# A change to a kernel

A Trainium2 kernel in Tile for eight cores. Each change is traced through the code before it is run; then its result is given, and at the end why.

## The inputs

From the reference program:

~~~python
D_MODEL = 1024
BATCH = 1
SEQ = 1024
DEPTH = 1
CHUNK = 64
N_META = 16
EPS = 1e-6
NEG = -1e30
ML_HEADS = 4
ML_DQK = 128
ML_DV = 256
ML_CONV = 4
GATE_CAP = 15.0
RT_HEADS = 4
RT_DQK = 128
RT_DV = 256
ROPE_BASE = 10000.0
D_MIX = ML_HEADS * ML_DV + RT_HEADS * RT_DV
COLUMN_SIZES = (
    ML_HEADS * ML_DQK,
    ML_HEADS * ML_DQK,
    ML_HEADS * ML_DV,
    ML_HEADS * ML_DV,
    ML_HEADS,
    ML_HEADS,
    RT_HEADS * RT_DQK,
    RT_HEADS * RT_DQK,
    RT_HEADS * RT_DV,
    RT_HEADS * RT_DV,
)
D_IN = sum(COLUMN_SIZES)
D_FF = 2816
FFN_CONV = 3
kernel_name = "hymba_mlstm_retention_convffn"
_drawn_inputs = setup_float32
def setup_float32(seed: int = 0) -> dict:
    key = jax.random.key(0)
    ks = jax.random.split(key, 20)
    f32 = jnp.float32
    nrm = lambda k, s, sc: jax.random.normal(k, s, f32) * sc
    return {
        "x": nrm(ks[0], (BATCH, SEQ, D_MODEL), 1.0),
        "meta_tokens": nrm(ks[1], (N_META, D_MODEL), 1.0),
        "norm_mix_g": 1.0 + nrm(ks[2], (DEPTH, D_MODEL), 0.02),
        "w_in": nrm(ks[3], (DEPTH, D_MODEL, D_IN), D_MODEL ** -0.5),
        "ml_conv_w": nrm(ks[4], (DEPTH, ML_CONV, 2 * ML_HEADS * ML_DQK), ML_CONV ** -0.5),
        "ml_b_i": nrm(ks[5], (DEPTH, ML_HEADS), 0.1),
        "ml_b_f": jnp.linspace(3.0, 6.0, ML_HEADS, dtype=f32)[None, :] + nrm(ks[6], (DEPTH, ML_HEADS), 0.1),
        "ml_norm_g": 1.0 + nrm(ks[7], (DEPTH, ML_HEADS * ML_DV), 0.02),
        "rt_norm_g": 1.0 + nrm(ks[8], (DEPTH, RT_HEADS * RT_DV), 0.02),
        "w_out": nrm(ks[9], (DEPTH, D_MIX, D_MODEL), D_MIX ** -0.5),
        "norm_ffn_g": 1.0 + nrm(ks[10], (DEPTH, D_MODEL), 0.02),
        "w_up": nrm(ks[11], (DEPTH, D_MODEL, D_FF), D_MODEL ** -0.5),
        "w_gate": nrm(ks[12], (DEPTH, D_MODEL, D_FF), D_MODEL ** -0.5),
        "ffn_conv_w": nrm(ks[13], (DEPTH, FFN_CONV, D_FF), FFN_CONV ** -0.5),
        "w_down": nrm(ks[14], (DEPTH, D_FF, D_MODEL), D_FF ** -0.5),
        "norm_final_g": 1.0 + nrm(ks[15], (D_MODEL,), 0.02),
    }
def setup_float32(seed=0):
    import zlib
    import numpy as np
    out = dict(_drawn_inputs(seed))
    spreads = {}
    factors = {'ml_b_i': 64.0,
     'ml_norm_g': 81.505,
     'rt_norm_g': 77.357,
     'norm_ffn_g': 12.533,
     'norm_final_g': 23.495}
    for name, (base, spread) in spreads.items():
        noise = np.random.default_rng([zlib.crc32(name.encode()), seed]).standard_normal(out[name].shape)
        drawn = base * np.exp(spread * noise) if base else spread * noise
        out[name] = __import__('jax').numpy.asarray(drawn.astype(out[name].dtype))
    for name, factor in factors.items():
        out[name] = (out[name] * factor).astype(out[name].dtype)
    return out
def setup_inputs():
    return {k: jnp.asarray(v).astype(jnp.bfloat16) for k, v in setup_float32(0).items()}
~~~

## The kernel

This version passes the check below. Parts that the changes do not touch are left out, as marked.

~~~python
import numpy as np
import ml_dtypes
import concourse.bass as bass
import concourse.tile as tile
from concourse import mybir
BF = mybir.dt.bfloat16
F32 = mybir.dt.float32
ACT = mybir.ActivationFunctionType
OP = mybir.AluOpType
AX = mybir.AxisListType
ALL = ("core_a", "core_b", "hbm")
GROUPS = [list(range(8))]
NEG = -1e30
EPS = 1e-6
T = 1040
def input_shard_spec():
    return {
        "w_up": (None, None, ALL),
        "w_gate": (None, None, ALL),
        "ffn_conv_w": (None, None, ALL),
    }
PC = {}
def _percore():
    cols = [("oh", 8), ("c15f", 9), ("addli", 9), ("ftab", 9), ("lgtab", 9), ("f", 1), ("f1", 1),
            ("fh", 1), ("f1h", 1), ("fe", 1), ("d3", 8)]
    n = 0
    for k, w in cols:
        PC[k] = (n, n + w)
        n += w
    tab = np.zeros((8, 128, n), np.float32)
    valid = np.ones((128, 9), np.float32)
    valid[16:, 0] = 0.0
    for c in range(8):
        f = 1.0 if c < 4 else 0.0
        h = c % 4
        def put(k, v):
            a, b = PC[k]
            tab[c, :, a:b] = v
        oh = np.zeros(8)
        oh[h] = 1
        oh[4 + h] = 1
        put("oh", oh)
        put("c15f", 15.0 * f * valid)
        put("addli", np.where(valid > 0, 0.0, NEG))
        put("ftab", f * valid)
        lg = np.log1p(-np.exp2(-(5.0 + h)))
        put("lgtab", (1 - f) * lg * valid)
        put("f", f)
        put("f1", 1 - f)
        put("fh", 0.5 * f)
        put("f1h", 0.5 * (1 - f))
        put("fe", f * 1e-3)
        d3 = np.zeros(8)
        d3[3] = d3[7] = 1 - f
        put("d3", d3)
    return tab
def _rope():
    d = 128
    inv = (10000.0 ** (-np.arange(0, d, 2, dtype=np.float64) / d))
    pos = np.arange(T) + 48.0
    ang = pos[None, :] * inv[:, None]
    tab = np.zeros((2, 128, 2, T), np.float32)
    tab[0, :, 0, :] = 0.5
    tab[1, :, 0, :] = np.concatenate([np.cos(ang)] * 2, 0)
    tab[1, :, 1, :] = np.concatenate([np.sin(ang)] * 2, 0)
    return tab.astype(ml_dtypes.bfloat16)
def _cbf():
    ident = np.eye(128)
    P = np.zeros((128, 128))
    for m in range(64):
# ... lines 71 to 73 left out
    E = np.zeros((128, 9, 128))
# ... lines 75 to 79 left out
def _cf32():
    tri = (np.arange(128)[:, None] <= np.arange(128)[None, :]).astype(np.float32)
    return np.concatenate([tri, np.eye(128), np.ones((128, 128))], 1).astype(np.float32)
def kernel(tc, ins, outs):
    nc = tc.nc
    out = outs[0]
    V, S, G, PE, SY = nc.vector, nc.scalar, nc.gpsimd, nc.tensor, nc.sync
    MM = PE.matmul
    pctab = _percore()
    d_pc = nc.inline_tensor(pctab, name="c_pc")
    d_rope = nc.inline_tensor(_rope(), name="c_rope")
    d_cb = nc.inline_tensor(_cbf(), name="c_bf")
    d_cf = nc.inline_tensor(_cf32(), name="c_f32")
    NPC = pctab.shape[2]
    pid = nc.partition_id()
# ... lines 95 to 97 left out
    offvo = head * 256 + isrt * 3080
# ... lines 99 to 101 left out
    with contextlib.ExitStack() as es:
        cp = es.enter_context(tc.sbuf_pool(name="const", bufs=1))
        ep_cm = tc.sbuf_pool(name="early", bufs=1)
        ep = ep_cm.__enter__()
        wk_cm = tc.sbuf_pool(name="worke", bufs=2)
        wk = wk_cm.__enter__()
        pst = es.enter_context(tc.psum_pool(name="pst", bufs=1))
        pmm = es.enter_context(tc.psum_pool(name="pmm", bufs=3))
        pgp = es.enter_context(tc.psum_pool(name="pgp", bufs=1))
        pat = es.enter_context(tc.psum_pool(name="pat", bufs=3))
        misc = pgp.tile([128, 512], F32, name="misc")
        mpos = [0]
        def mcol(n):
            a = mpos[0]
            mpos[0] += n
            assert mpos[0] <= 512
            return misc[:, a:a + n]
        def ptp(shape, dt=BF):
            return pst.tile(shape, dt, name="tp", tag="tp")
        def pab(shape):
            return pat.tile(shape, BF, name="atb", tag="at")
        def pm(shape):
            return pmm.tile(shape, F32, name="mm", tag="mm")
        def pa(shape):
            return pat.tile(shape, F32, name="at", tag="at")
        xm = ep.tile([16, 1024], BF, name="xm")
        xb = [ep.tile([128, 1024], BF, name=f"xb{i}") for i in range(8)]
        wvo = ep.tile([128, 8, 512], BF, name="wvo")
        wqk = ep.tile([128, 8, 256], BF, name="wqk")
        wg = ep.tile([128, 8, 8], BF, name="wg")
        g1 = cp.tile([128, 8], BF, name="g1")
        cb = cp.tile([128, 1664], BF, name="cb")
        cf = cp.tile([128, 384], F32, name="cf")
        pc = cp.tile([128, NPC], F32, name="pc")
        rope = ep.tile([128, 2, T], BF, name="rope")
        vecs = cp.tile([64, 128], BF, name="vecs")
        b8 = cp.tile([128, 8], BF, name="b8")
        V.memset(vecs[:], 0.0)
        wr = w_in[0].rearrange("(k p) n -> p k n", p=128)
        SY.dma_start(out=xb[0][:], in_=x[0, 0:128, :])
        SY.dma_start(out=cb[:], in_=d_cb[:, :])
        SY.dma_start(out=xb[1][:], in_=x[0, 128:256, :])
        SY.dma_start(out=xm[:], in_=ins["meta_tokens"][:, :])
        S.dma_start(out=wvo[:, :, 0:256], in_=wr[:, :, bass.ds(offvo + 1024, 256)])
        SY.dma_start(out=g1[:], in_=ins["norm_mix_g"][0].rearrange("(k p) -> p k", p=128))
        SY.dma_start(out=xb[2][:], in_=x[0, 256:384, :])
        SY.dma_start(out=wg[:], in_=wr[:, :, 3072:3080])
        SY.dma_start(out=xb[3][:], in_=x[0, 384:512, :])
        S.dma_start(out=wvo[:, :, 256:512], in_=wr[:, :, bass.ds(offvo + 2048, 256)])
        SY.dma_start(out=pc[:], in_=d_pc[bass.ds(pid, 1), :, :].rearrange("a p n -> (a p) n"))
        for i in range(4, 8):
            SY.dma_start(out=xb[i][:], in_=x[0, i * 128:(i + 1) * 128, :])
        cw = ins["ml_conv_w"]
        fcw = ins["ffn_conv_w"]
        G.dma_start(out=b8[:, 0:4], in_=ins["ml_b_i"][0:1, :].broadcast_to([128, 4]))
        G.dma_start(out=b8[:, 4:8], in_=ins["ml_b_f"][0:1, :].broadcast_to([128, 4]))
        SY.dma_start(out=vecs[0:4, :], in_=cw[0][:, bass.ds(head * 128, 128)])
        SY.dma_start(out=vecs[4:8, :], in_=cw[0][:, bass.ds(head * 128 + 512, 128)])
        SY.dma_start(out=cf[:], in_=d_cf[:, :])
        SY.dma_start(out=wqk[:, :, 0:128], in_=wr[:, :, bass.ds(offqk, 128)])
        SY.dma_start(out=wqk[:, :, 128:256], in_=wr[:, :, bass.ds(offqk + 512, 128)])
        SY.dma_start(out=vecs[16:24, :], in_=ins["norm_ffn_g"][0].rearrange("(k p) -> k p", p=128))
        SY.dma_start(out=vecs[24:32, :], in_=ins["norm_final_g"][:].rearrange("(k p) -> k p", p=128))
        SY.dma_start(out=vecs[32:34, :], in_=ins["ml_norm_g"][0][bass.ds(head * 256, 256)].rearrange("(k p) -> k p", p=128))
        SY.dma_start(out=vecs[34:36, :], in_=ins["rt_norm_g"][0][bass.ds(head * 256, 256)].rearrange("(k p) -> k p", p=128))
        SY.dma_start(out=vecs[36:42, :], in_=fcw[0][:, 0:256].rearrange("t (m p) -> t m p", p=128))
        SY.dma_start(out=vecs[42:45, 0:96], in_=fcw[0][:, 256:352])
        SY.dma_start(out=rope[:], in_=d_rope[bass.ds(isrt, 1), :, :, :].rearrange("a p s t -> (a p) s t"))
        own = [cp.tile([66, 1024], BF, name=f"own{i}") for i in range(2)]
        for hf in range(2):
            SY.dma_start(out=own[hf][0:64, :], in_=x[0][bass.ds(pid * 64 + hf * 512, 64), :])
        SY.dma_start(out=own[0][64:66, :], in_=ins["meta_tokens"][14:16, :])
        wo = cp.tile([128, 16, 1024], BF, name="wo")
        wor = ins["w_out"][0].rearrange("(t p) n -> p t n", p=128)
        for i in range(4):
            SY.dma_start(out=wo[:, i * 4:(i + 1) * 4, :], in_=wor[:, i * 4:(i + 1) * 4, :])
        wu = cp.tile([128, 8, 704], BF, name="wu")
        SY.dma_start(out=wu[:, :, 0:352], in_=ins["w_up"][0].rearrange("(k p) n -> p k n", p=128))
        SY.dma_start(out=wu[:, :, 352:704], in_=ins["w_gate"][0].rearrange("(k p) n -> p k n", p=128))
        wd = cp.tile([128, 8, 3, 1024], BF, name="wd")
        wdr = ins["w_down"][0].rearrange("(c f) n -> f c n", c=8)
        for t in range(3):
            r = 128 if t < 2 else 96
            SY.dma_start(out=wd[0:r, 0:4, t, :], in_=wdr[t * 128:t * 128 + r, 0:4, :])
            SY.dma_start(out=wd[0:r, 4:8, t, :], in_=wdr[t * 128:t * 128 + r, 4:8, :])
        ident = cb[:, 0:128]
        Pm = cb[:, 128:256]
        maskb = cb[:, 256:384]
        onesb = cb[:, 384:512]
        Eh = cb[:, 512:1664].rearrange("p (c n) -> p c n", c=9)
        tri = cf[:, 0:128]
        identf = cf[:, 128:256]
        onesf = cf[:, 256:384]
        def pcc(k):
            a, b = PC[k]
            return pc[:, a:b]
        nhalf = cp.tile([128, 8], F32, name="nhalf")
        V.memset(nhalf[:], -0.5)
        lowc = cp.tile([9, 128], F32, name="lowc")
        V.memset(lowc[:], -3e38)
        lne = cp.tile([128, 2], F32, name="lne")
        V.memset(lne[:, 0:1], float(np.log(1e-6)))
        V.memset(lne[:, 1:2], 1.0)
        def fold_g():
            V.tensor_tensor(wg[:], wg[:], g1[:].unsqueeze(2).broadcast_to([128, 8, 8]), OP.mult)
        def fold_vo(h):
            for k in range(8):
                V.tensor_scalar(wvo[:, k, h * 256:h * 256 + 256], wvo[:, k, h * 256:h * 256 + 256], g1[:, k:k + 1], None, OP.mult)
        def fold_qk():
            for k in range(8):
                V.tensor_scalar(wqk[:, k, :], wqk[:, k, :], g1[:, k:k + 1], None, OP.mult)
        vt = gn = dg = bsel = bi15 = None
        def params():
            nonlocal vt, gn, dg, bsel, bi15
            pv = pab([128, 64])
            PE.transpose(pv[:], vecs[:], ident[0:64, 0:64])
            vt = cp.tile([128, 64], F32, name="vt")
            V.tensor_copy(vt[:], pv[:])
            gn = cp.tile([128, 2], F32, name="gn")
            gtmp = cp.tile([128, 2], F32, name="gtmp")
            V.tensor_scalar(gtmp[:], vt[:, 34:36], pcc("f1"), None, OP.mult)
            V.scalar_tensor_tensor(gn[:], vt[:, 32:34], pcc("f"), gtmp[:], OP.mult, OP.add)
            weff = cp.tile([128, 8], F32, name="weff")
            V.scalar_tensor_tensor(weff[:], vt[:, 0:8], pcc("f"), pcc("d3"), OP.mult, OP.add)
            dg = cp.tile([128, 8, 128], BF, name="dg")
            for t in range(8):
                G.tensor_scalar(dg[:, t, :], ident, weff[:, t:t + 1], None, OP.mult)
            bs8 = cp.tile([128, 8], F32, name="bs8")
            V.tensor_tensor(bs8[:], b8[:], pcc("oh"), OP.mult)
            bsel = cp.tile([128, 2], F32, name="bsel")
            V.tensor_reduce(bsel[:], bs8[:].rearrange("p (a b) -> p a b", a=2), AX.X, OP.add)
            bi15 = cp.tile([128, 1], F32, name="bi15")
            V.tensor_scalar(bi15[:], bsel[:, 0:1], 1.0 / 15.0, None, OP.mult)
        uT = ep.tile([128, 8, T], BF, name="uT")
        vaug = ep.tile([128, 9, 258], BF, name="vaug")
        gate = ep.tile([128, 9, 256], BF, name="gate")
        qraw = ep.tile([128, T + 3], BF, name="qraw")
        kraw = ep.tile([128, T + 3], BF, name="kraw")
        qT = ep.tile([128, T], BF, name="qT")
        kT = ep.tile([128, T], BF, name="kT")
        V.memset(vaug[:, :, 256:258], 1.0)
        V.memset(qraw[:, 0:3], 0.0)
        V.memset(kraw[:, 0:3], 0.0)
        Cf = cp.tile([128, 257], F32, name="Cf")
        Cb = ep.tile([128, 8, 257], BF, name="Cb")
        def chunk_cols(c):
            return (0, 16) if c == 0 else (16 + (c - 1) * 128, 128)
        gt = cp.tile([128, 9, 8], F32, name="gt")
        V.memset(gt[:], 0.0)
        gpm = mcol(72).rearrange("p (c e) -> p c e", c=9)
        def front(c):
            c0, n = chunk_cols(c)
            xin = xm if c == 0 else xb[c - 1]
            ss = wk.tile([128, 4], F32, name="ss", bufs=4)
            xn = wk.tile([128, 1024], BF, name="xn", bufs=3)
            S.activation(xn[:n], xin[:n], ACT.Square, accum_out=ss[:n, 0:1])
            V.tensor_scalar(ss[:n, 1:2], ss[:n, 0:1], 1.0 / 1024, EPS, OP.mult, OP.add)
            G.tensor_tensor(ss[:n, 2:3], ss[:n, 1:2], nhalf[:n, 0:1], OP.pow)
            V.tensor_scalar(xn[:n], xin[:n], ss[:n, 2:3], None, OP.mult)
            tp = pab([128, 8, 128])
            for k in range(8):
                PE.transpose(tp[:, k, 0:n], xn[:n, k * 128:(k + 1) * 128], ident[0:n, 0:n])
            V.tensor_copy(uT[:, :, c0:c0 + n], tp[:, :, 0:n])
            for k in range(8):
                MM(gpm[:n, c, :], uT[:, k, c0:c0 + n], wg[:, k, :], start=(k == 0), stop=(k == 7))
        def vo(c):
            c0, n = chunk_cols(c)
            vo = pm([128, 512])
            for k in range(8):
                MM(vo[:n], uT[:, k, c0:c0 + n], wvo[:, k, :], start=(k == 0), stop=(k == 7))
            S.copy(vaug[:n, c, 0:256], vo[:n, 0:256])
            th = wk.tile([128, 256], F32, name="th")
            S.activation(th[:n], vo[:n, 256:512], ACT.Tanh, scale=0.5)
            Z = wk.tile([128, 256], F32, name="Z", bufs=1)
            V.tensor_scalar(Z[:n], vo[:n, 256:512], pcc("f1h")[:n], pcc("fh")[:n], OP.mult, OP.add)
            V.scalar_tensor_tensor(gate[:n, c, :], th[:n], 1.0, Z[:n], OP.add, OP.mult)
        def qk(c0, n):
            for wi, (raw, dst) in enumerate(((qraw, qT), (kraw, kT))):
                p = pm([128, 512])
                for k in range(8):
                    MM(p[:, 0:n], wqk[:, k, wi * 128:(wi + 1) * 128], uT[:, k, c0:c0 + n], start=(k == 0), stop=(k == 7))
                S.copy(raw[:, 3 + c0:3 + c0 + n], p[:, 0:n])
                a = pm([128, 512])
                for t in range(4):
                    MM(a[:, 0:n], dg[:, wi * 4 + t, :], raw[:, c0 + t:c0 + t + n], start=(t == 0), stop=(t == 3))
                b = pm([128, 512])
                MM(b[:, 0:n], Pm, raw[:, 3 + c0:3 + c0 + n], start=True, stop=True)
                th = wk.tile([128, 512], F32, name="thq", bufs=1)
                S.activation(th[:, 0:n], a[:, 0:n], ACT.Tanh, scale=0.5)
                X = wk.tile([128, 512], BF, name="X", bufs=1)
                V.scalar_tensor_tensor(X[:, 0:n], th[:, 0:n], pcc("fh"), rope[:, 0, c0:c0 + n], OP.mult, OP.add)
                r1 = X
                V.tensor_tensor(r1[:, 0:n], a[:, 0:n], X[:, 0:n], OP.mult)
                r2 = wk.tile([128, 512], BF, name="r2", bufs=1)
                V.tensor_tensor(r2[:, 0:n], b[:, 0:n], rope[:, 1, c0:c0 + n], OP.mult)
                V.tensor_tensor(dst[:, c0:c0 + n], r1[:, 0:n], r2[:, 0:n], OP.add)
        def gates():
            n = 9
            V.tensor_tensor(gt[:16, 0, :], gpm[:16, 0, :], pcc("oh")[:16], OP.mult)
            V.tensor_tensor(gt[:, 1:9, :], gpm[:, 1:9, :], pcc("oh")[:, None, :].broadcast_to([128, 8, 8]), OP.mult)
            sel = wk.tile([128, 9, 2], F32, name="sel", bufs=1)
            V.tensor_reduce(sel[:], gt[:].rearrange("p c (a b) -> p c a b", a=2), AX.X, OP.add)
            GB = wk.tile([128, 64], F32, name="GB", bufs=1)
            V.memset(GB[:], 0.0)
            gw = wk.tile([128, 6, 9], F32, name="gw", bufs=1)
            t1, LI, z, az, ez, LF = [gw[:, i, :] for i in range(6)]
            V.tensor_scalar(z, sel[:, :, 1], bsel[:, 1:2], None, OP.add)
            V.scalar_tensor_tensor(az, z, -1.0, z, OP.mult, OP.max)
            S.activation(ez, az, ACT.Exp, scale=-1.0)
            S.activation(az, ez, ACT.Ln, bias=lne[:, 1:2])
            S.activation(t1, sel[:, :, 0], ACT.Tanh, scale=1.0 / 15, bias=bi15[:])
            V.scalar_tensor_tensor(LF, z, 0.0, az, OP.min, OP.subtract)
            V.tensor_tensor(LF, LF, pcc("ftab"), OP.mult)
            V.tensor_tensor(LF, LF, pcc("lgtab"), OP.add)
            V.tensor_tensor(LI, t1, pcc("c15f"), OP.mult)
            V.tensor_tensor(LI, LI, pcc("addli"), OP.add)
            pB = mcol(9)
            MM(pB, tri, LF, start=True, stop=True)
            pr2 = mcol(9)
            MM(pr2[0:1], onesf[:, 0:1], LF, start=True, stop=True)
            V.tensor_copy(GB[:, 32:41], pB)
            V.tensor_tensor(GB[:, 0:9], LI, pB, OP.subtract)
            pT = mcol(128)
            PE.transpose(pT[0:64], GB[:], identf)
            M = wk.tile([9, 128], F32, name="M", bufs=1)
            V.tensor_tensor_scan(M[:], pT[0:9], lowc[:], -3e38, OP.max, OP.max)
            pr = mcol(9)
            MM(pr[0:1], M[:, 127:128], identf[0:9, 0:9], start=True, stop=True)
            mr = wk.tile([1, 64], F32, name="mr", bufs=1)
            V.memset(mr[:], 0.0)
            V.memset(mr[:, 0:1], NEG)
            prs = wk.tile([1, 32], F32, name="prs", bufs=1)
            V.tensor_copy(prs[:, 16:25], pr2[0:1])
            V.tensor_copy(prs[:, 0:9], pr[0:1])
            V.tensor_tensor_scan(mr[:, 1:10], prs[:, 0:9], prs[:, 16:25], NEG, OP.max, OP.add)
            V.tensor_tensor(mr[:, 16:25], mr[:, 0:9], prs[:, 0:9], OP.max)
            V.tensor_tensor(mr[:, 32:41], mr[:, 0:9], mr[:, 16:25], OP.subtract)
            pcol = mcol(1)
            MM(pcol[0:9], mr[:, 0:9], onesf[0:1, 0:1], start=True, stop=True)
            pbc = mcol(48)
            MM(pbc, onesf[0:1, :], mr[:, 0:48], start=True, stop=True)
            mpc = wk.tile([9, 1], F32, name="mpc", bufs=1)
            V.tensor_copy(mpc[:], pcol[0:9])
            nmu = wk.tile([9, 128], F32, name="nmu", bufs=1)
            V.tensor_scalar(nmu[:], M[:], mpc[:], -1.0, OP.max, OP.mult)
            Rs = wk.tile([128, 128], BF, name="Rs", bufs=1)
            V.memset(Rs[:], 0.0)
            V.tensor_copy(Rs[0:9, :], nmu[:])
            rr = wk.tile([9, 128], F32, name="rr", bufs=1)
            V.tensor_tensor(rr[:], nmu[:], Rs[0:9, :], OP.subtract)
            mid = wk.tile([9, 128], BF, name="mid", bufs=1)
            V.tensor_copy(mid[:], rr[:])
            V.tensor_copy(Rs[32:41, :], mid[:])
            V.tensor_tensor(Rs[64:73, :], rr[:], mid[:], OP.subtract)
            bc = wk.tile([128, 48], F32, name="bc", bufs=1)
            V.tensor_copy(bc[:], pbc)
            pmc = mcol(9)
            PE.transpose(pmc, nmu[:], identf[0:9, 0:9])
            gx = wk.tile([128, 5, 9], F32, name="gx", bufs=1)
            Gs, wc, dec, enm, mc = [gx[:, i, :] for i in range(5)]
            V.tensor_scalar(Gs, GB[:, 0:9], float(np.log(128.0 ** -0.5)), None, OP.add)
            V.tensor_tensor(wc, Gs, bc[:, 16:25], OP.subtract)
            S.activation(wc, wc, ACT.Exp)
            S.activation(dec, bc[:, 32:41], ACT.Exp)
            V.tensor_tensor(mc, pmc, GB[:, 32:41], OP.subtract)
            S.activation(enm, mc, ACT.Exp, scale=2.0, bias=lne[:, 0:1])
            return Rs, Gs, bc, enm, wc, dec
        snd = [cp.tile([128, 8, 2, 66], BF, name="sndA"), cp.tile([128, 8, 2, 64], BF, name="sndB")]
        def attn0(gs):
            Rs, Gs, bc, enm, wc, dec = gs
            D = mcol(16)[0:16]
            MM(D, Eh[:, 0, 0:16], Rs[:, 0:16], start=True, stop=False)
            MM(D, ident[:, 0:16], maskb[:, 0:16], start=False, stop=True)
            W = wk.tile([16, 16], BF, name="W0", bufs=1)
            S.activation(W[:], D, ACT.Exp, bias=Gs[0:16, 0:1])
            s = mcol(16)[0:16]
            MM(s, kT[:, 0:16], qT[:, 0:16], start=True, stop=True)
            sT = wk.tile([16, 16], BF, name="sT0", bufs=1)
            V.tensor_tensor(sT[:], s, W[:], OP.mult)
            tk = ptp([128, 8, 128])
            PE.transpose(tk[0:16, 0, :], kT[:, 0:16], ident)
            kw = wk.tile([16, 128], BF, name="kw0", bufs=1)
            V.tensor_scalar(kw[:], tk[0:16, 0, :], wc[0:16, 0:1], None, OP.mult)
            Z = pa([128, 512])
            dn = mcol(2)
            MM(Z[:, 256:512], kw[:], vaug[0:16, 0, 0:256], start=True, stop=True)
            MM(dn[:, 0:1], kw[:], vaug[0:16, 0, 256:257], start=True, stop=True)
            V.tensor_copy(Cf[:, 0:256], Z[:, 256:512])
            V.tensor_copy(Cf[:, 256:257], dn[:, 0:1])
            S.copy(Cb[:, 0, :], Cf[:])
            H = Z[0:16, 0:256]
            MM(H, sT[:], vaug[0:16, 0, 0:256], start=True, stop=True)
            MM(dn[0:16, 1:2], sT[:], vaug[0:16, 0, 256:257], start=True, stop=True)
            st = wk.tile([16, 6], F32, name="st0", bufs=1)
            V.bn_stats(st[:], H)
            mv = wk.tile([16, 2], F32, name="mv0", bufs=1)
            V.bn_aggr(mv[:], st[:])
            ad = wk.tile([16, 4], F32, name="ad0", bufs=1)
            S.activation(ad[:, 0:1], dn[0:16, 1:2], ACT.Square, scale=pcc("fe")[0:16])
            V.scalar_tensor_tensor(ad[:, 1:2], ad[:, 0:1], enm[0:16, 0:1], mv[:, 1:2], OP.max, OP.add)
            G.tensor_tensor(ad[:, 2:3], ad[:, 1:2], nhalf[0:16, 0:1], OP.pow)
            y = wk.tile([16, 256], BF, name="y0", bufs=1)
            V.tensor_scalar(y[:], H, mv[:, 0:1], ad[:, 2:3], OP.subtract, OP.mult)
            V.tensor_tensor(y[:], y[:], gate[0:16, 0, :], OP.mult)
            for t in range(2):
                PE.transpose(tk[:, 1 + t, 0:16], y[:, t * 128:(t + 1) * 128], ident[0:16, 0:16])
            for t in range(2):
                V.tensor_scalar(snd[0][:, :, t, 0:2], tk[:, 1 + t:2 + t, 14:16].broadcast_to([128, 8, 2]), gn[:, t:t + 1], None, OP.mult)
        def attn(hf, gs):
# ... lines 411 to 418 left out
            W = wk.tile([128, 4, 128], BF, name="W", bufs=1)
# ... lines 420 to 426 left out
            kw = wk.tile([128, 4, 128], BF, name="kw", bufs=1)
# ... lines 428 to 431 left out
            E = wk.tile([128, 4, 128], BF, name="E", bufs=1)
# ... lines 433 to 443 left out
            for jp in range(2):
                U = pa([128, 2, 256])
# ... lines 446 to 456 left out
            st = wk.tile([128, 4, 6], F32, name="st", bufs=1)
            mv = wk.tile([128, 4, 2], F32, name="mv", bufs=1)
            ad = wk.tile([128, 4, 4], F32, name="ad", bufs=1)
            y = wk.tile([128, 4, 256], BF, name="y", bufs=1)
            Hs = []
            for jp in range(2):
                H = pa([128, 2, 256])
# ... lines 464 to 479 left out
            for jp in range(2):
                V.tensor_scalar(y[:, jp * 2, :], Hs[jp][:, 0, :], mv[:, jp * 2, 0:1], ad[:, 2, jp * 2:jp * 2 + 1], OP.subtract, OP.mult)
                S.activation(y[:, jp * 2 + 1, :], Hs[jp][:, 1, :], ACT.Identity, bias=ad[:, 3, jp * 2 + 1:jp * 2 + 2], scale=ad[:, 2, jp * 2 + 1:jp * 2 + 2])
                V.tensor_tensor(y[:, jp * 2:jp * 2 + 2, :], y[:, jp * 2:jp * 2 + 2, :], gate[:, f + jp * 2:f + jp * 2 + 2, :], OP.mult)
                for jj in range(2):
                    j = jp * 2 + jj
                    for t in range(2):
                        PE.transpose(th[:, t, j, :], y[:, j, t * 128:(t + 1) * 128], ident)
            sd = snd[hf]
            o = 2 if hf == 0 else 0
            V.tensor_scalar(sd[:, :, 0, o:o + 64], th[:, 0].rearrange("p j (a b) -> p (j a) b", a=2), gn[:, 0:1], None, OP.mult)
            S.activation(sd[:, :, 1, o:o + 64], th[:, 1].rearrange("p j (a b) -> p (j a) b", a=2), ACT.Copy, scale=gn[:, 1:2])
        rh = [cp.tile([128, 8, 2, 66], BF, name="rhA"), cp.tile([128, 8, 2, 64], BF, name="rhB")]
        def xchg(dst, src, pat, a2a=True):
            with tc.collective(replica_groups=GROUPS, shared_outs=[dst], sems=1) as cc:
                (rv,) = cc.sems
                if a2a:
                    inc = cc.remote_dma_broadcast_einops(dst, src, remote_sem=rv, rearrange=pat)
                else:
                    inc = cc.remote_dma_broadcast_einops(dst, src, remote_sem=rv, repeat=pat)
                cc.wait_inc(rv, inc, acquire=[dst])
        halves = [[1, 2, 3, 4], [5, 6, 7, 8]]
        pieces = [[(0, 264), (264, 264)], [(528, 512)]]
        def send(hf):
            xchg(rh[hf][:].rearrange("p r t n -> p r (t n)"), snd[hf][:].rearrange("p r t n -> p r (t n)"), "R p S f -> S p R f")
        for c in (1, 0, 2):
            front(c)
            if c == 1:
                fold_g()
        fold_vo(0)
        fold_vo(1)
        vo(1)
        vo(0)
        front(3)
        front(4)
        vo(2)
        vo(3)
        for c in (5, 6, 7, 8):
            front(c)
        params()
        gs = gates()
        vo(4)
        fold_qk()
        for (c0, n) in pieces[0]:
            qk(c0, n)
        attn0(gs)
        attn(0, gs)
        send(0)
        for c in halves[1]:
            vo(c)
        for (c0, n) in pieces[1]:
            qk(c0, n)
        attn(1, gs)
        send(1)
        wk_cm.__exit__(None, None, None)
        ep_cm.__exit__(None, None, None)
        lp = es.enter_context(tc.sbuf_pool(name="late", bufs=1, reuse_waits="tile"))
        h1 = [lp.tile([128, 8, 66], F32, name="h1A"), lp.tile([128, 8, 64], F32, name="h1B")]
        us = [lp.tile([128, 8, 64], BF, name=f"us{i}") for i in range(2)]
        uh = lp.tile([128, 8, 2], BF, name="uh")
        sqt = [lp.tile([128, 8, 66], BF, name=f"sq{i}") for i in range(2)]
        hgt = [lp.tile([128, 8, 66], F32, name=f"hg{i}") for i in range(2)]
        sml = [lp.tile([66, 72], F32, name=f"sml{i}") for i in range(2)]
        ua = [lp.tile([128, 8, 8, 64], BF, name=f"ua{i}") for i in range(2)]
        upS = lp.tile([128, 3, 2 + 1024], BF, name="upS")
        asd = [lp.tile([128, 8, 3, 64], BF, name=f"asd{i}") for i in range(2)]
        ard = [lp.tile([128, 8, 3, 64], BF, name=f"ard{i}") for i in range(2)]
        wk = es.enter_context(tc.sbuf_pool(name="workl", bufs=2, reuse_waits="tile"))
        def rstd_col(src, n, hf):
            sq = sqt[hf]
            S.activation(sq[:, :, 0:n], src, ACT.Square)
            pss = mcol(1)
            for k in range(8):
                MM(pss[0:n], sq[:, k, 0:n], onesb[:, 0:1], start=(k == 0), stop=(k == 7))
            rc = sml[hf][:, 68:70]
            V.tensor_scalar(rc[0:n, 0:1], pss[0:n], 1.0 / 1024, EPS, OP.mult, OP.add)
            G.tensor_tensor(rc[0:n, 1:2], rc[0:n, 0:1], nhalf[0:n, 0:1], OP.pow)
            return rc
        def mix(hf):
            n = 66 if hf == 0 else 64
            no = n - 64
            xo = ptp([128, 8, 66])
            for k in range(8):
                PE.transpose(xo[:, k, 0:n], own[hf][0:n, k * 128:(k + 1) * 128], ident[0:n, 0:n])
            h = h1[hf]
            if no:
                V.tensor_copy(h[:, :, 2:66], xo[:, :, 0:64])
                V.tensor_copy(h[:, :, 0:2], xo[:, :, 64:66])
            else:
                V.tensor_copy(h[:], xo[:, :, 0:64])
            for b in range(2):
                p = pm([128, 4, 66])
                for m in range(4):
                    nt = b * 4 + m
                    for kt in range(16):
                        MM(p[:, m, 0:n], wo[:, kt, nt * 128:(nt + 1) * 128], rh[hf][:, kt // 2, kt % 2, :], start=(kt == 0), stop=(kt == 15))
                V.tensor_tensor(h[:, b * 4:b * 4 + 4, :], h[:, b * 4:b * 4 + 4, :], p[:, :, 0:n], OP.add)
            rc = rstd_col(h[:], n, hf)
            dgr = sml[hf]
            V.tensor_scalar(dgr[0:n, 0:n], identf[0:n, 0:n], rc[0:n, 1:2], None, OP.mult)
            pb = mcol(66)
            MM(pb[:, 0:n], onesf[0:n, :], dgr[0:n, 0:n], start=True, stop=True)
            hg = hgt[hf]
            V.tensor_tensor(hg[:, :, 0:n], h[:], vt[:, 16:24].unsqueeze(2).broadcast_to([128, 8, n]), OP.mult)
            V.tensor_tensor(us[hf][:], hg[:, :, no:n], pb[:, None, no:n].broadcast_to([128, 8, 64]), OP.mult)
            if no:
                V.tensor_tensor(uh[:], hg[:, :, 0:2], pb[:, None, 0:2].broadcast_to([128, 8, 2]), OP.mult)
            xchg(ua[hf][:].rearrange("p r k n -> p r (k n)"), us[hf][:].rearrange("p k n -> p (k n)"), "R p f -> S p R f", a2a=False)
        def ffn(hf):
            if True:
                V.memset(asd[hf][96:128, :, 2, :], 0.0)
            for m in range(3):
# ... lines 592 to 605 left out
                def cw_(t):
                    i = 36 + t * 2 + m if m < 2 else 42 + t
                    return vt[0:r, i:i + 1]
                a0 = wk.tile([128, 512], F32, name="a0")
                V.tensor_scalar(a0[0:r], upS[0:r, m, o:o + 512], cw_(0), None, OP.mult)
                a1 = wk.tile([128, 512], F32, name="a1")
                V.scalar_tensor_tensor(a1[0:r], upS[0:r, m, o + 1:o + 513], cw_(1), a0[0:r], OP.mult, OP.add)
                a2 = wk.tile([128, 512], F32, name="a2")
                V.scalar_tensor_tensor(a2[0:r], upS[0:r, m, o + 2:o + 514], cw_(2), a1[0:r], OP.mult, OP.add)
                th = wk.tile([128, 512], F32, name="thf")
                S.activation(th[0:r], a2[0:r], ACT.Tanh, scale=0.5)
                sl = wk.tile([128, 512], F32, name="sl")
# ... lines 618 to 621 left out
        yo = [lp.tile([64, 1024], BF, name=f"yo{i}") for i in range(2)]
        ya = [lp.tile([64, 8, 1024], BF, name=f"ya{i}", tag="ya", bufs=1) for i in range(1)]
        def down(hf):
# ... lines 625 to 633 left out
            y = wk.tile([128, 8, 64], F32, name="yf", bufs=1)
            V.tensor_tensor(y[:], h1[hf][:, :, no:no + 64], p[:], OP.add)
            rc = rstd_col(y[:], 64, hf)
            yg = wk.tile([128, 8, 64], F32, name="yg", bufs=1)
# ... lines 638 to 643 left out
            if hf:
                ya.append(lp.tile([64, 8, 1024], BF, name="ya1", tag="ya", bufs=1))
# ... lines 646 to 654 left out
~~~

## The check

Each version is built for the chip and then run in the instruction-level simulator with its race detector on. The run must end, and the outputs must be finite and agree with the reference within bounds. A version can fail by a data race, a semaphore race, a deadlock, NaN or inf, wrong values, a read of memory that it has not written, or a refusal by the build. The simulator fills memory that was never written with NaN and refuses most reads of bytes that still belong to an earlier tile. Tile gives a tile its slot at its first write; tiles of one tag take their slots in the order in which the code first writes them, while other ready work may be reordered; a deadlock over slots is found when the kernel is built.

## Change 1, to the kernel above

~~~diff
--- before.py
+++ after.py
@@ -21,7 +21,7 @@
     }
 PC = {}
 def _percore():
-    cols = [("oh", 8), ("c15f", 9), ("addli", 9), ("ftab", 9), ("lgtab", 9), ("f", 1), ("f1", 1),
+    cols = [("oh", 8), ("c15f", 9), ("addli", 9), ("ftab", 9), ("nftab", 9), ("lgtab", 9), ("f", 1), ("f1", 1),
             ("fh", 1), ("f1h", 1), ("fe", 1), ("d3", 8)]
     n = 0
     for k, w in cols:
@@ -43,6 +43,7 @@
         put("c15f", 15.0 * f * valid)
         put("addli", np.where(valid > 0, 0.0, NEG))
         put("ftab", f * valid)
+        put("nftab", -f * valid)
         lg = np.log1p(-np.exp2(-(5.0 + h)))
         put("lgtab", (1 - f) * lg * valid)
         put("f", f)
@@ -138,34 +139,35 @@
         b8 = cp.tile([128, 8], BF, name="b8")
         V.memset(vecs[:], 0.0)
         wr = w_in[0].rearrange("(k p) n -> p k n", p=128)
+        cw = ins["ml_conv_w"]
+        fcw = ins["ffn_conv_w"]
         SY.dma_start(out=xb[0][:], in_=x[0, 0:128, :])
-        SY.dma_start(out=cb[:], in_=d_cb[:, :])
+        SY.dma_start(out=cb[:, 0:128], in_=d_cb[:, 0:128])
         SY.dma_start(out=xb[1][:], in_=x[0, 128:256, :])
         SY.dma_start(out=xm[:], in_=ins["meta_tokens"][:, :])
+        SY.dma_start(out=g1[:], in_=ins["norm_mix_g"][0].rearrange("(k p) -> p k", p=128))
+        SY.dma_start(out=wg[:], in_=wr[:, :, 3072:3080])
+        SY.dma_start(out=xb[2][:], in_=x[0, 256:384, :])
+        SY.dma_start(out=xb[3][:], in_=x[0, 384:512, :])
+        SY.dma_start(out=pc[:], in_=d_pc[bass.ds(pid, 1), :, :].rearrange("a p n -> (a p) n"))
         S.dma_start(out=wvo[:, :, 0:256], in_=wr[:, :, bass.ds(offvo + 1024, 256)])
-        SY.dma_start(out=g1[:], in_=ins["norm_mix_g"][0].rearrange("(k p) -> p k", p=128))
-        SY.dma_start(out=xb[2][:], in_=x[0, 256:384, :])
-        SY.dma_start(out=wg[:], in_=wr[:, :, 3072:3080])
-        SY.dma_start(out=xb[3][:], in_=x[0, 384:512, :])
-        S.dma_start(out=wvo[:, :, 256:512], in_=wr[:, :, bass.ds(offvo + 2048, 256)])
-        SY.dma_start(out=pc[:], in_=d_pc[bass.ds(pid, 1), :, :].rearrange("a p n -> (a p) n"))
         for i in range(4, 8):
             SY.dma_start(out=xb[i][:], in_=x[0, i * 128:(i + 1) * 128, :])
-        cw = ins["ml_conv_w"]
-        fcw = ins["ffn_conv_w"]
         G.dma_start(out=b8[:, 0:4], in_=ins["ml_b_i"][0:1, :].broadcast_to([128, 4]))
         G.dma_start(out=b8[:, 4:8], in_=ins["ml_b_f"][0:1, :].broadcast_to([128, 4]))
         SY.dma_start(out=vecs[0:4, :], in_=cw[0][:, bass.ds(head * 128, 128)])
         SY.dma_start(out=vecs[4:8, :], in_=cw[0][:, bass.ds(head * 128 + 512, 128)])
-        SY.dma_start(out=cf[:], in_=d_cf[:, :])
+        SY.dma_start(out=vecs[16:24, :], in_=ins["norm_ffn_g"][0].rearrange("(k p) -> k p", p=128))
+        SY.dma_start(out=vecs[24:32, :], in_=ins["norm_final_g"][:].rearrange("(k p) -> k p", p=128))
         SY.dma_start(out=wqk[:, :, 0:128], in_=wr[:, :, bass.ds(offqk, 128)])
         SY.dma_start(out=wqk[:, :, 128:256], in_=wr[:, :, bass.ds(offqk + 512, 128)])
-        SY.dma_start(out=vecs[16:24, :], in_=ins["norm_ffn_g"][0].rearrange("(k p) -> k p", p=128))
-        SY.dma_start(out=vecs[24:32, :], in_=ins["norm_final_g"][:].rearrange("(k p) -> k p", p=128))
+        SY.dma_start(out=cf[:], in_=d_cf[:, :])
         SY.dma_start(out=vecs[32:34, :], in_=ins["ml_norm_g"][0][bass.ds(head * 256, 256)].rearrange("(k p) -> k p", p=128))
         SY.dma_start(out=vecs[34:36, :], in_=ins["rt_norm_g"][0][bass.ds(head * 256, 256)].rearrange("(k p) -> k p", p=128))
         SY.dma_start(out=vecs[36:42, :], in_=fcw[0][:, 0:256].rearrange("t (m p) -> t m p", p=128))
         SY.dma_start(out=vecs[42:45, 0:96], in_=fcw[0][:, 256:352])
+        SY.dma_start(out=cb[:, 128:1664], in_=d_cb[:, 128:1664])
+        SY.dma_start(out=wvo[:, :, 256:512], in_=wr[:, :, bass.ds(offvo + 2048, 256)])
         SY.dma_start(out=rope[:], in_=d_rope[bass.ds(isrt, 1), :, :, :].rearrange("a p s t -> (a p) s t"))
         own = [cp.tile([66, 1024], BF, name=f"own{i}") for i in range(2)]
         for hf in range(2):
@@ -202,8 +204,17 @@
         lne = cp.tile([128, 2], F32, name="lne")
         V.memset(lne[:, 0:1], float(np.log(1e-6)))
         V.memset(lne[:, 1:2], 1.0)
+        ecol = cp.tile([128, 9], F32, name="ecol")
+        V.memset(ecol[:], float(np.e))
+        warm = cp.tile([128, 1], F32, name="warm")
+        S.activation(warm[:], lne[:, 1:2], ACT.Ln)
+        wgs = ep.tile([128, 8, 2], BF, name="wgs")
         def fold_g():
             V.tensor_tensor(wg[:], wg[:], g1[:].unsqueeze(2).broadcast_to([128, 8, 8]), OP.mult)
+            wgt = ep.tile([128, 8, 8], F32, name="wgt")
+            V.tensor_tensor(wgt[:], wg[:], pcc("oh")[:, None, :].broadcast_to([128, 8, 8]), OP.mult)
+            with nc.allow_low_precision(reason="one-hot selection, a single non-zero term"):
+              V.tensor_reduce(wgs[:], wgt[:].rearrange("p k (a b) -> p k a b", a=2), AX.X, OP.add)
         def fold_vo(h):
             for k in range(8):
                 V.tensor_scalar(wvo[:, k, h * 256:h * 256 + 256], wvo[:, k, h * 256:h * 256 + 256], g1[:, k:k + 1], None, OP.mult)
@@ -225,7 +236,9 @@
             V.scalar_tensor_tensor(weff[:], vt[:, 0:8], pcc("f"), pcc("d3"), OP.mult, OP.add)
             dg = cp.tile([128, 8, 128], BF, name="dg")
             for t in range(8):
-                G.tensor_scalar(dg[:, t, :], ident, weff[:, t:t + 1], None, OP.mult)
+                V.tensor_scalar(dg[:, t, :], ident, weff[:, t:t + 1], None, OP.mult)
+        def bparams():
+            nonlocal bsel, bi15
             bs8 = cp.tile([128, 8], F32, name="bs8")
             V.tensor_tensor(bs8[:], b8[:], pcc("oh"), OP.mult)
             bsel = cp.tile([128, 2], F32, name="bsel")
@@ -246,9 +259,8 @@
         Cb = ep.tile([128, 8, 257], BF, name="Cb")
         def chunk_cols(c):
             return (0, 16) if c == 0 else (16 + (c - 1) * 128, 128)
-        gt = cp.tile([128, 9, 8], F32, name="gt")
-        V.memset(gt[:], 0.0)
-        gpm = mcol(72).rearrange("p (c e) -> p c e", c=9)
+        gpm = mcol(18).rearrange("p (c e) -> p c e", c=9)
+        V.memset(gpm[:, 0, :], 0.0)
         def front(c):
             c0, n = chunk_cols(c)
             xin = xm if c == 0 else xb[c - 1]
@@ -263,18 +275,27 @@
                 PE.transpose(tp[:, k, 0:n], xn[:n, k * 128:(k + 1) * 128], ident[0:n, 0:n])
             V.tensor_copy(uT[:, :, c0:c0 + n], tp[:, :, 0:n])
             for k in range(8):
-                MM(gpm[:n, c, :], uT[:, k, c0:c0 + n], wg[:, k, :], start=(k == 0), stop=(k == 7))
-        def vo(c):
-            c0, n = chunk_cols(c)
-            vo = pm([128, 512])
-            for k in range(8):
-                MM(vo[:n], uT[:, k, c0:c0 + n], wvo[:, k, :], start=(k == 0), stop=(k == 7))
-            S.copy(vaug[:n, c, 0:256], vo[:n, 0:256])
-            th = wk.tile([128, 256], F32, name="th")
-            S.activation(th[:n], vo[:n, 256:512], ACT.Tanh, scale=0.5)
-            Z = wk.tile([128, 256], F32, name="Z", bufs=1)
-            V.tensor_scalar(Z[:n], vo[:n, 256:512], pcc("f1h")[:n], pcc("fh")[:n], OP.mult, OP.add)
-            V.scalar_tensor_tensor(gate[:n, c, :], th[:n], 1.0, Z[:n], OP.add, OP.mult)
+                MM(gpm[:n, c, :], uT[:, k, c0:c0 + n], wgs[:, k, :], start=(k == 0), stop=(k == 7))
+        def vpart(c, m):
+            p = pm([128, 2, 256])
+            n = chunk_cols(c)[1]
+            for i in range(m):
+                c0 = chunk_cols(c + i)[0]
+                for k in range(8):
+                    MM(p[:n, i, :], uT[:, k, c0:c0 + n], wvo[:, k, 0:256], start=(k == 0), stop=(k == 7))
+            S.copy(vaug[:n, c:c + m, 0:256], p[:n, 0:m, :])
+        def opart(c, m):
+            p = pm([128, 2, 256])
+            n = chunk_cols(c)[1]
+            for i in range(m):
+                c0 = chunk_cols(c + i)[0]
+                for k in range(8):
+                    MM(p[:n, i, :], uT[:, k, c0:c0 + n], wvo[:, k, 256:512], start=(k == 0), stop=(k == 7))
+            th = wk.tile([128, 2, 256], F32, name="th", tag="th", bufs=2)
+            S.activation(th[:n, 0:m], p[:n, 0:m, :], ACT.Tanh, scale=0.5)
+            Z = wk.tile([128, 2, 256], BF, name="Z", bufs=1)
+            S.activation(Z[:n, 0:m], p[:n, 0:m, :], ACT.Identity, scale=pcc("f1h")[:n], bias=pcc("fh")[:n])
+            V.scalar_tensor_tensor(gate[:n, c:c + m, :], th[:n, 0:m], 1.0, Z[:n, 0:m], OP.add, OP.mult)
         def qk(c0, n):
             for wi, (raw, dst) in enumerate(((qraw, qT), (kraw, kT))):
                 p = pm([128, 512])
@@ -286,7 +307,7 @@
                     MM(a[:, 0:n], dg[:, wi * 4 + t, :], raw[:, c0 + t:c0 + t + n], start=(t == 0), stop=(t == 3))
                 b = pm([128, 512])
                 MM(b[:, 0:n], Pm, raw[:, 3 + c0:3 + c0 + n], start=True, stop=True)
-                th = wk.tile([128, 512], F32, name="thq", bufs=1)
+                th = wk.tile([128, 512], F32, name="thq", tag="th", bufs=2)
                 S.activation(th[:, 0:n], a[:, 0:n], ACT.Tanh, scale=0.5)
                 X = wk.tile([128, 512], BF, name="X", bufs=1)
                 V.scalar_tensor_tensor(X[:, 0:n], th[:, 0:n], pcc("fh"), rope[:, 0, c0:c0 + n], OP.mult, OP.add)
@@ -297,32 +318,31 @@
                 V.tensor_tensor(dst[:, c0:c0 + n], r1[:, 0:n], r2[:, 0:n], OP.add)
         def gates():
             n = 9
-            V.tensor_tensor(gt[:16, 0, :], gpm[:16, 0, :], pcc("oh")[:16], OP.mult)
-            V.tensor_tensor(gt[:, 1:9, :], gpm[:, 1:9, :], pcc("oh")[:, None, :].broadcast_to([128, 8, 8]), OP.mult)
-            sel = wk.tile([128, 9, 2], F32, name="sel", bufs=1)
-            V.tensor_reduce(sel[:], gt[:].rearrange("p c (a b) -> p c a b", a=2), AX.X, OP.add)
             GB = wk.tile([128, 64], F32, name="GB", bufs=1)
             V.memset(GB[:], 0.0)
             gw = wk.tile([128, 6, 9], F32, name="gw", bufs=1)
-            t1, LI, z, az, ez, LF = [gw[:, i, :] for i in range(6)]
-            V.tensor_scalar(z, sel[:, :, 1], bsel[:, 1:2], None, OP.add)
-            V.scalar_tensor_tensor(az, z, -1.0, z, OP.mult, OP.max)
-            S.activation(ez, az, ACT.Exp, scale=-1.0)
-            S.activation(az, ez, ACT.Ln, bias=lne[:, 1:2])
-            S.activation(t1, sel[:, :, 0], ACT.Tanh, scale=1.0 / 15, bias=bi15[:])
-            V.scalar_tensor_tensor(LF, z, 0.0, az, OP.min, OP.subtract)
-            V.tensor_tensor(LF, LF, pcc("ftab"), OP.mult)
-            V.tensor_tensor(LF, LF, pcc("lgtab"), OP.add)
+            t1, LI, z, az, m0, lz = [gw[:, i, :] for i in range(6)]
+            V.tensor_scalar(z, gpm[:, :, 1], bsel[:, 1:2], None, OP.add)
+            V.scalar_tensor_tensor(az, z, -1.0, z, OP.mult, OP.min)
+            G.tensor_tensor(lz, ecol[:], az, OP.pow)
+            V.scalar_tensor_tensor(m0, z, 0.0, pcc("ftab"), OP.min, OP.mult)
+            V.tensor_tensor(m0, m0, pcc("lgtab"), OP.add)
+            S.activation(lz, lz, ACT.Ln, bias=lne[:, 1:2])
+            S.activation(t1, gpm[:, :, 0], ACT.Tanh, scale=1.0 / 15, bias=bi15[:])
+            V.tensor_tensor(lz, lz, pcc("nftab"), OP.mult)
             V.tensor_tensor(LI, t1, pcc("c15f"), OP.mult)
             V.tensor_tensor(LI, LI, pcc("addli"), OP.add)
             pB = mcol(9)
-            MM(pB, tri, LF, start=True, stop=True)
+            MM(pB, tri, m0, start=True, stop=False)
+            MM(pB, tri, lz, start=False, stop=True)
             pr2 = mcol(9)
-            MM(pr2[0:1], onesf[:, 0:1], LF, start=True, stop=True)
-            V.tensor_copy(GB[:, 32:41], pB)
+            MM(pr2[0:1], onesf[:, 0:1], m0, start=True, stop=False)
+            MM(pr2[0:1], onesf[:, 0:1], lz, start=False, stop=True)
             V.tensor_tensor(GB[:, 0:9], LI, pB, OP.subtract)
+            Bc = wk.tile([128, 9], F32, name="Bc", bufs=1)
             pT = mcol(128)
             PE.transpose(pT[0:64], GB[:], identf)
+            V.tensor_copy(Bc[:], pB)
             M = wk.tile([9, 128], F32, name="M", bufs=1)
             V.tensor_tensor_scan(M[:], pT[0:9], lowc[:], -3e38, OP.max, OP.max)
             pr = mcol(9)
@@ -343,10 +363,10 @@
             mpc = wk.tile([9, 1], F32, name="mpc", bufs=1)
             V.tensor_copy(mpc[:], pcol[0:9])
             nmu = wk.tile([9, 128], F32, name="nmu", bufs=1)
-            V.tensor_scalar(nmu[:], M[:], mpc[:], -1.0, OP.max, OP.mult)
             Rs = wk.tile([128, 128], BF, name="Rs", bufs=1)
             V.memset(Rs[:], 0.0)
-            V.tensor_copy(Rs[0:9, :], nmu[:])
+            V.tensor_scalar(nmu[:], M[:], mpc[:], -1.0, OP.max, OP.mult)
+            V.tensor_scalar(Rs[0:9, :], M[:], mpc[:], -1.0, OP.max, OP.mult)
             rr = wk.tile([9, 128], F32, name="rr", bufs=1)
             V.tensor_tensor(rr[:], nmu[:], Rs[0:9, :], OP.subtract)
             mid = wk.tile([9, 128], BF, name="mid", bufs=1)
@@ -363,7 +383,7 @@
             V.tensor_tensor(wc, Gs, bc[:, 16:25], OP.subtract)
             S.activation(wc, wc, ACT.Exp)
             S.activation(dec, bc[:, 32:41], ACT.Exp)
-            V.tensor_tensor(mc, pmc, GB[:, 32:41], OP.subtract)
+            V.tensor_tensor(mc, pmc, Bc[:], OP.subtract)
             S.activation(enm, mc, ACT.Exp, scale=2.0, bias=lne[:, 0:1])
             return Rs, Gs, bc, enm, wc, dec
         snd = [cp.tile([128, 8, 2, 66], BF, name="sndA"), cp.tile([128, 8, 2, 64], BF, name="sndB")]
@@ -502,33 +522,31 @@
         pieces = [[(0, 264), (264, 264)], [(528, 512)]]
         def send(hf):
             xchg(rh[hf][:].rearrange("p r t n -> p r (t n)"), snd[hf][:].rearrange("p r t n -> p r (t n)"), "R p S f -> S p R f")
-        for c in (1, 0, 2):
+        fold_g()
+        bparams()
+        for c in (1, 2, 0, 3, 4, 5, 6, 7, 8):
             front(c)
-            if c == 1:
-                fold_g()
-        fold_vo(0)
-        fold_vo(1)
-        vo(1)
-        vo(0)
-        front(3)
-        front(4)
-        vo(2)
-        vo(3)
-        for c in (5, 6, 7, 8):
-            front(c)
+            if c == 4:
+                fold_vo(0)
+        gs = gates()
         params()
-        gs = gates()
-        vo(4)
         fold_qk()
+        for c in (1, 3, 5, 7):
+            vpart(c, 2)
+        vpart(0, 1)
         for (c0, n) in pieces[0]:
             qk(c0, n)
+        fold_vo(1)
         attn0(gs)
+        opart(1, 2)
+        opart(3, 2)
+        opart(0, 1)
         attn(0, gs)
         send(0)
-        for c in halves[1]:
-            vo(c)
         for (c0, n) in pieces[1]:
             qk(c0, n)
+        opart(5, 2)
+        opart(7, 2)
         attn(1, gs)
         send(1)
         wk_cm.__exit__(None, None, None)
@@ -558,7 +576,7 @@
         def mix(hf):
             n = 66 if hf == 0 else 64
             no = n - 64
-            xo = ptp([128, 8, 66])
+            xo = pmm.tile([128, 8, 66], BF, name="xo", tag="mm")
             for k in range(8):
                 PE.transpose(xo[:, k, 0:n], own[hf][0:n, k * 128:(k + 1) * 128], ident[0:n, 0:n])
             h = h1[hf]
~~~

### Trace

1. The diff, hunk by hunk.
 - `_percore`: new table `nftab`; `pc` grows from 57 to 66 floats.
 - Loads: reordered; `cb` is split into columns 0:128 and 128:1664, and the second half of `wvo` moves to `SY`.
 - New tiles `ecol`, `warm` (const) and `wgs`, `wgt` (early); `fold_g` also selects two gate columns.
 - `dg` is written on `V`; `bparams` is split out of `params`.
 - `gt` is gone; `gpm` has 18 columns of `misc`, and column pair 0 is zeroed in PSUM.
 - `vo` becomes `vpart` and `opart`, on tag "mm"; `thq` and `th` share tag "th".
 - `gates`: new softplus form, `pB` and `pr2` as two-matmul groups, `Bc`, `Rs`.
 - Main sequence reordered; `xo` moves from tag "tp" to "mm".

2. Tables and loads. `put("nftab", -f * valid)` has shape (128, 9), matching its nine columns. Is any column of `cb` unwritten? 0:128 and 128:1664 cover all 1664, and `ident` lies wholly in the first. `Pm`, `maskb` and `Eh` lie in the second, and Tile orders their readers after that load. Both halves of `wvo` are written once before `fold_vo`. `cw` and `fcw` are defined before use.

3. Gate selection. `wg` holds columns 3072:3080: four input gates, then four forget gates. `oh` has ones at h and 4+h. `wgt` is [128,8,8] F32; the reduce over b=4 gives [128,8,2] into `wgs`. Only one term is non-zero and it is already bf16, so the bf16 output is exact. The low-precision reduce is wrapped in `nc.allow_low_precision`. `fold_g()` is now called before every `front`, so `wgs` is written before its first read. `bparams()` sets `bsel` and `bi15` before `gates()`, which does not use `vt`, `gn` or `dg`; `params()` precedes `qk` and `attn0`.

4. `gpm`. Does `gates` read unwritten PSUM at chunk 0? `V.memset(gpm[:, 0, :], 0.0)` writes 128 partitions by two fp32 columns, legal for VectorE since the dtype is 4 bytes. `front(0)` then writes partitions 0:16 with `start=(k == 0)`, which clears bits and not data, so 16:128 keep zero. Chunks 1 to 8 write all 128 partitions. There z is `bsel` on the padded rows, and `ftab`, `nftab`, `lgtab`, `c15f` and `addli` mask them as before. The memset comes earlier in the same tile, and Tile serializes two engines on one bank.

5. Softplus. `az = min(-z, z) = -|z|`; `lz = e^az` on GpSimd, with all operands in SBUF; then Ln with bias 1 gives ln(1+e^-|z|). `m0 = min(z,0)*f + lgtab`, and `lz` is multiplied by -f. Their sum equals the old `LF`, term by term. `ecol` is memset over [128,9]. With az at most 0 the power stays in (0,1], so the logarithm is finite.

6. The two-matmul groups. `MM(pB, tri, m0, start=True, stop=False)` is ready before `lz` is. Can `MM(pr2[0:1], ..., m0, start=True, ...)` be issued between it and `MM(pB, tri, lz, start=False, ...)`? All sit in the `misc` bank. The Trainium skill (PSUM) states that a `first_mm` clears the bits of the whole 2 KiB bank on the quadrants written, here quadrant 0, so the later `pB` matmul would overwrite partitions 0 to 31 and lose `m0`. In code order the sequence is pB, pB, pr2, pr2, which is correct. Tile tracks dependencies per bank within one tensor, and two TensorE instructions of one bank keep queue order without a semaphore. If that edge follows the code, nothing intervenes; the skill's TensorE page says matmuls complete in program order. The remaining doubt is whether the scheduler could treat disjoint columns as free to swap. The bank-level tracking argues against it.

7. Rest of `gates`. Does anything still need `GB[:, 32:41]`? `mc` now reads `Bc`, copied from `pB`. The transpose reads all 64 columns, which the memset covers, and only `pT[0:9]` is used. `Rs[0:9]` receives bf16 of the same expression that `nmu` holds, after its memset, so `rr` is the same residue. `misc` columns shrink by 54, so the 512 assert is safer.

8. `vpart` and `opart`. `pm([128, 2, 256])` is 2048 bytes, one bank. For c=1: i=0 runs k 0..7, then i=1 starts and clears bits, but group 0 is finished and its data stays. Calls at 1, 3, 5, 7 cover chunks 1 to 8; (0,1) covers chunk 0 with n=16. `opart` runs at 1, 3, 0 before `attn(0)` and at 5, 7 before `attn(1)`, so every `gate` row is written in time. `fold_vo(1)` precedes them. `Z` by Identity takes scale f1h and bias fh, the old affine. For the mLSTM cores it is exactly 0.5; for the others bf16 rounding adds little to the already-bf16 `gate`.

9. Slots. Tag "th" has two slots of 2048 bytes: four `thq` uses, then `opart(1)`, `(3)`, `(0)`, two `thq`, then `opart(5)`, `(7)`. Each is freed by its own following VectorE op, which needs no later tile of that tag. "mm" has three: `qk` holds p, a, b, all released within the iteration. In `mix`, `xo` holds 8*66*2 = 1056 bytes and then two `p` tiles follow. `xo` is freed by the copies to `h`, which wait for early-pool readers; those come earlier in the code. No cycle appears. The bf16 transposes write runs of 66 or 64 elements at 132-byte pitch: even and word-aligned, as the skill's PSUM page requires.

10. Space, in bytes rounded to 32 per tile, from the printed allocations.
 - const: 115296, after dropping `gt` (288) and adding `ecol` 64, `warm` 32, `pc` 32.
 - early: 73728, including `wgs` 32 and `wgt` 256.
 - worke: 23072. "th" is 4096, replacing 2048+2048; `Z` remains 1024; `sel` 96 is replaced by `Bc` 64.
 The sum is 212096 against about 212,800, leaving about 700; net growth is 96. Unseen lines of `attn` could hold more tiles, but the printed ones fit.

11. Remaining operands. `dg` on `V` reads `ident` and the pointer scalar `weff` from SBUF partition 0. `warm` reads `lne` after its memset and is never consumed. PSUM stays at 1+3+1+3 = 8 banks.

12. Weighing. No certain fault was found. The riskiest new access is the `pB` group left open while `lz` is computed, with `pr2` starting in the same bank; it closes if Tile keeps TensorE order per bank of `misc`. The SBUF margin is thin but grows by only 96 bytes. The forecast is that it passes.

Verdict before the run: it passes the check (chance of passing: 75 in 100).

### Result

The version read memory that it had not written, or went out of bounds.

~~~text
concourse.bass_interp.WorkerFailure: Worker process crashed during simulation: 1 (exit code 1), 2 (exit code 1), 3 (exit code 1), 4 (exit code 1), 5 (exit code 1), 6 (exit code 1), 7 (exit code 1), 8 (exit code 1)
Worker 1 raised RuntimeError: Attempt to read data for sbuf tensor gate_207 (id: 38) accessed memory that's uninitialized
(The other workers' errors are in this exception's `raised`, and on stderr.)
~~~

## Trying a fix

Worker 1 read bytes of the SBUF tile `gate` that nothing had written. In the failing version only `opart` writes `gate`, at `gate[:n, c:c + m, :]`. `attn0` reads `gate[0:16, 0, :]` to scale `y`. The only writer of chunk 0 is `opart(0, 1)`, and the change calls it after `attn0(gs)`; `vo(0)` formerly ran before it. Tile orders a read after writes that precede it in the code, so here the read simply comes first. Step 8 compared `opart(0, 1)` with `attn(0, gs)` and missed this earlier reader. The repair must write chunk 0 before `attn0` but after `fold_vo(1)`, which scales the `wvo` columns it uses. Moving that one call does both. Chunks 1 to 8 and the `vpart` calls precede their likely readers in `attn`.

~~~diff
--- before.py
+++ after.py
@@ -538,8 +538,8 @@
             qk(c0, n)
         fold_vo(1)
+        opart(0, 1)
         attn0(gs)
         opart(1, 2)
         opart(3, 2)
-        opart(0, 1)
         attn(0, gs)
         send(0)
~~~

The sixteen partitions of chunk 0 that `attn0` reads are now written first, with folded weights. No tile is added, so space stays the same. On tags "th", "mm" and `Z` only the order of three `opart` calls changes, and each frees its slots by its own operations. What remains is a fault hidden behind this one: the open `pB` group beside `pr2` in `misc`, or the zeroed rows of `gpm`. Both look sound in code order, so a pass is expected. Chance of passing: 85 in 100.

The patched version passed the check.

The patched version passes, which confirms that chunk 0 of `gate` was the missing write; it was not run on a chip. The patch cures the fault: the multiply in `attn0` gets its real factor. It gives up only the late place of `opart(0, 1)`. Moving `attn0(gs)` below that call would also put the write first. The pass does not prove each remaining hunk, which no run tested alone. That `attn` reads only rows of `gate` already written rests on `f`, which is set in left-out lines; the pass bears it out.

## Why change 1 failed

Tile derives dependencies from accesses in traced order. A read traced before a write gets no edge from it; the write waits for the read.

On a chip (not run) the same order would multiply `y` by whatever that SBUF held, and `y` goes through `snd[0]` into the exchange, so the values would be wrong. This follows from the code's order.

The trace in hindsight. Step 8 went wrong in concluding "so every `gate` row is written in time." It tested the rows against `attn` and passed over the fully printed `attn0`, although the diff's own hunk of the main sequence shows `attn0(gs)` three calls before `opart(0, 1)`. Listing every reader of `gate` would have shown it.

Step 12 named the `pB` group as the riskiest access. The patched version keeps that group as it is and passes the check, so it was not what failed here. The forecast of a pass in step 12 rested on the missed reader of step 8 and was wrong.

To carry over. When a change splits a producer into parts and moves the calls, list every reader of each row, including the special case for the first chunk, and check that each row's writer is called above its first reader.
